# A change to a kernel

A Trainium2 kernel in raw Bass. Each change is traced through the code before it is run; then its result is given, and at the end why.

## The inputs

From the reference program:

~~~python
D_MODEL = 1024
BATCH = 1
SEQ = 1024
DEPTH = 1
HEAD_DIM = 64
ATTN_WIDTH = 3 * D_MODEL // 4
N_ATTN_HEADS = ATTN_WIDTH // HEAD_DIM
CONV_WIDTH = D_MODEL - ATTN_WIDTH
MIX_WIDTH = ATTN_WIDTH + CONV_WIDTH
IN_WIDTH = 4 * ATTN_WIDTH + 4 * CONV_WIDTH
CONV_K = 3
DILATED_PATTERNS = ((128, 1), (512, 4), (2048, 16))
BLOCK = 128
ROPE_THETA = 10000.0
NORM_EPS = 1e-6
N_MEM = 256
EPS = 1e-6
MLSTM_HEADS = 4
MLSTM_HEAD_DIM = D_MODEL // MLSTM_HEADS
MLSTM_DIM = MLSTM_HEADS * MLSTM_HEAD_DIM
MLSTM_CHUNK = 128
CONV_WIDTH_2 = 4
SGU_GROUPS = 8
SGU_GROUP_DIM = D_MODEL // SGU_GROUPS
SGU_DIM = SGU_GROUPS * SGU_GROUP_DIM
SGU_CHUNK = 128
N_BRANCH = 2
IN_WIDTHS = (2 * MLSTM_DIM, MLSTM_DIM, MLSTM_DIM, MLSTM_HEADS, MLSTM_HEADS, SGU_DIM, SGU_DIM, N_BRANCH * D_MODEL)
IN_DIM = sum(IN_WIDTHS)
SPLIT_POINTS = tuple(int(s) for s in np.cumsum(IN_WIDTHS)[:-1])
XATTN_HEADS = 4
XATTN_HEAD_DIM = D_MODEL // XATTN_HEADS
XATTN_DIM = XATTN_HEADS * XATTN_HEAD_DIM
def setup_inputs(seed=0):
    out = dict(first_inputs(seed))
    for name, value in second_inputs(seed + 1).items():
        if name != "x":
            out[name + "_2"] = value
    return out
def setup_inputs(seed=0):
    import zlib
    import numpy as np
    out = dict(_drawn_inputs(seed))
    spreads = {}
    factors = {'norm_post_g': 4.059,
     'norm_mix_g_2': 3.753,
     'b_gate_2': 8.0,
     'conv_b_2': 49.031,
     'mh_norm_g_2': 6.629,
     'sgu_norm_g_2': 8.0,
     'b_s_2': 5.117,
     'norm_x_g_2': 8.0,
     'norm_mem_g_2': 8.0,
     'norm_moe_g_2': 3.042,
     'b_rg_2': 34.19,
     'b_re_2': 19.67,
     'norm_f_g_2': 7.917}
    for name, (base, spread) in spreads.items():
        noise = np.random.default_rng([zlib.crc32(name.encode()), seed]).standard_normal(out[name].shape)
        drawn = base * np.exp(spread * noise) if base else spread * noise
        out[name] = __import__('jax').numpy.asarray(drawn.astype(out[name].dtype))
    for name, factor in factors.items():
        out[name] = (out[name] * factor).astype(out[name].dtype)
    return out
~~~

## The kernel

This version passes the check below. Parts that the changes do not touch are left out, as marked.

~~~python
import math
from contextlib import ExitStack
import numpy as np
import concourse.bass as bass
from concourse import mybir
F32 = mybir.dt.float32
F32R = mybir.dt.float32r
I32 = mybir.dt.int32
U32 = mybir.dt.uint32
ALU = mybir.AluOpType
ACT = mybir.ActivationFunctionType
AX = mybir.AxisListType.X
P = 128
D = 1024
S = 1024
KC = D // P
NT = S // P
BANK = 512
# ... lines 19 to 21 left out
AW = 768
NH = AW // HD
CW = 256
SCALE = HD ** -0.5
MH, MD, MV = 4, 256, 257
NMEM = 256
# ... lines 28 to 61 left out
    return np.ascontiguousarray(np.concatenate([c[n] for n in CONST_COLS], axis=1).astype(np.float32))
class Tally:
    def __init__(self, nc, ctx, name):
        self.sem, self.n = ctx.enter_context(nc.semaphore(name)), 0
    def inc(self, ins, by=1):
# ... lines 67 to 69 left out
class Core:
    def __init__(self, nc, io, ctx):
        self.nc, self.io, self.ctx, self.in_use = nc, io, ctx, []
# ... lines 73 to 77 left out
    def sem(self, name):
        self.in_use.append(self.nc.alloc_semaphore(name=name))
        return self.in_use[-1]
    def retire_semaphores(self, keep=()):
# ... lines 82 to 96 left out
    def __init__(self, nc, stack, name, shape, side=None):
        self.hi = stack.enter_context(nc.sbuf_tensor(f"{name}_hi", shape, F32R, side=side))
        self.lo = stack.enter_context(nc.sbuf_tensor(f"{name}_lo", shape, F32R, side=side))
HEADS_OF_CHUNK = {"vo": 2, "g": 4}
class Weights:
    def __init__(self, c, stack, tag, sources, groups, R=12, pre=KC, first=None, side=None):
        nc, tag = c.nc, f"{tag}_w"
        self.c, self.tag, self.sources, self.groups, self.R, self.pre = c, tag, sources, groups, R, pre
# ... lines 105 to 111 left out
        self.done, self.freed = c.sem(f"{tag}_done"), c.sem(f"{tag}_freed")
# ... lines 113 to 117 left out
        self.first = {i: min((g for g, x in enumerate(groups) if x[0] == i), default=0) for i in range(len(sources))}
# ... lines 119 to 121 left out
        for i in range(len(sources)):
            kinds = [x[1] for x in groups if x[0] == i]
            if kinds and kinds[0] in HEADS_OF_CHUNK:
                for k in range(KC):
                    head = k // HEADS_OF_CHUNK[kinds[0]]
                    self.by_heads[KC * i + k] = max(g for g, x in enumerate(groups) if x[0] == i and x[2] == head)
            self.counted.append(self.counted[-1] + (0 if KC * i in self.by_heads else KC - 1))
    def extend(self, stack, side=None):
# ... lines 130 to 145 left out
    def load(self, sp, q0=0, q1=None):
# ... lines 147 to 174 left out
    def prepare(self, pool, n0=0, n1=None):
        for n in range(n0, self.pre if n1 is None else n1):
            self.round_hi(pool, self.c.nc.gpsimd.tensor_copy, n)
            self.take_lo(pool, self.c.nc.gpsimd.tensor_tensor, n)
# ... lines 179 to 186 left out
    def before(self, act, g):
        if g >= len(self.groups):
            return
        copy = lambda out, in_: self.c.nc.scalar.activation(out, in_, ACT.Copy)
# ... lines 191 to 196 left out
        i, kind = self.groups[g][0:2]
# ... lines 198 to 211 left out
def by_rows(w, a, b):
    return w.rearrange("(p k) n -> p k n", k=KC)[:, :, a:b]
def by_chunks(w, a, b):
    return w.rearrange("(k p) n -> p k n", p=P)[:, :, a:b]
# ... lines 216 to 220 left out
class Banks:
    N = 4
# ... lines 223 to 231 left out
        i, kind, a, w, t = weights.groups[g]
# ... lines 233 to 241 left out
def matmul_groups(pe, weights, hT, ps, n_banks, span=None, begun=0):
# ... lines 243 to 245 left out
    for g in span or range(len(weights.groups)):
        i, kind, a, w, t = weights.groups[g]
# ... lines 248 to 268 left out
        ins.then_inc(weights.done, 1)
        yield g
def first_weights(c, stack):
    w = c.io["w_in"]
    qk_cols, v_at, g_at, c_at = 2 * AW, 2 * AW, 3 * AW, 4 * AW
# ... lines 274 to 287 stand in the diff
        sources.append(([by_rows(w, i * BANK, (i + 1) * BANK)], BANK))
    at["v"] = len(groups)
    for a, wd in ((0, BANK), (BANK, AW - BANK)):
        groups += [(len(sources), "rows", 0, wd, t) for t in range(NT)]
        sources.append(([by_rows(w, v_at + a, v_at + a + wd)], wd))
# ... lines 293 to 306 left out
    weights = Weights(c, stack, "p1", sources, groups, R=11, pre=0)
    weights.at = at
    return weights
class HeadBuffers:
    def __init__(self, c, stack):
        nc = c.nc
        with nc.sbuf_tensor("conv_z", [P, 4, S], F32) as self.conv_z:
            pass
        first = stack.enter_context(nc.sbuf_tensor("att_qk_first", [P, 2, S], F32))
        self.logc = stack.enter_context(nc.sbuf_tensor("logc", [P, S], F32))[:, :]
        self.scales = stack.enter_context(nc.sbuf_tensor("att_scales", [P, 2, BANK], F32))
        self.v_rows = stack.enter_context(nc.sbuf_tensor("att_v", [P, 2, 2 * BANK], F32))
# ... lines 319 to 324 left out
    def load_qk(self, engine, hp, q_dram, k_dram):
        b = hp % 2
        engine.dma_start(self.qk[b][:, 0, :], q_dram[hp]).then_inc(self.qk_in[b], 16)
        engine.dma_start(self.qk[b][:, 1, :], k_dram[hp]).then_inc(self.qk_in[b], 16)
# ... lines 329 to 331 left out
def memory_products(pe, weights, kT, vT, ps, n_banks, span):
    for g in span:
        i, kind, a, w, t = weights.groups[g]
# ... lines 335 to 355 left out
        ins.then_inc(weights.done, 1)
        yield g
def project_first(c, weights, hT, q_dram, k_dram, v_dram, mixT, heads, vo_dram, g_dram):
    nc, io = c.nc, c.io
    groups, at = weights.groups, weights.at
    n_vo, n_0 = at["vo"], at["q"]
    n_qk, n_v, n_c = at["v"], at["conv"], at["gate"]
# ... lines 363 to 369 stand in the diff
    n_xs, n_x, n_sq, n_gain = mixT[:, 0:2, :], mixT[:, 2:2 + SLOTS, :], mixT[:, 6, :], mixT[:, 7, :]
    m_x = n_x[:, SLOTS - TM:SLOTS, :]
    with ExitStack() as s:
# ... lines 373 to 376 left out
        rms_ready, scaled, turned = c.sem("n1_rms"), c.sem("n1_scaled"), c.sem("n1_turned")
        rounded, rest, eps_ready = c.sem("n1_rounded"), c.sem("n1_rest"), c.sem("n1_eps")
        m_ss = s.enter_context(nc.sbuf_tensor("nm_ss", [P, 3, TM], F32))
# ... lines 380 to 386 stand in the diff
        cw = s.enter_context(nc.sbuf_tensor("conv_taps", [P, 3, CW // P], F32))
        cz, v_sb = heads.conv_z, heads.v_rows
        cu = s.enter_context(nc.sbuf_tensor("conv_u", [P, S + 2], F32))
        ps = s.enter_context(nc.psum_tensor("p1_ps", [P, NB, BANK], F32))
        pt = s.enter_context(nc.psum_tensor("p1_pt", [P, 2, BANK], F32))
        qk_sb = s.enter_context(nc.sbuf_tensor("p1_qk", [P, 2, BANK // P, P], F32))
        tables_in = c.sem("rope_tables_in")
        done, freed = weights.done, weights.freed
# ... lines 395 to 400 left out
        m_junk = qk_sb[:, :, :, :].rearrange("p a j n -> p (a j n)")
# ... lines 402 to 408 stand in the diff
                def load_rows(t):
# ... lines 410 to 417 stand in the diff
                sp.dma_start(n_gain, io["norm_pre_g"].partition_broadcast(P)).then_inc(g_in, 16)
                weights.load(sp, 2, 4)
                sp.dma_start(c.small[:, P:], io["consts"][:, P:CONST_AT["cos"]]).then_inc(c.const_rest, 16)
                for t in range(TM):
                    sp.wait_ge(m_scaled, t + 1)
                    load_rows(SLOTS - TM + t)
                weights.load(sp, 4, 2 * (n_src + 1))
# ... lines 425 to 427 left out
                weights.load(sp, 2 * (n_src + 1))
                sp.wait_ge(c.const_rest, 16)
# ... lines 430 to 437 stand in the diff
                heads.load_v(sp, 0, v_dram)
            @block.gpsimd
            def _(pool):
                a = CONST_AT["cos"]
                pool.dma_start(cs[:, :], io["consts"][:, a:a + 2 * NT * 32]).then_inc(tables_in, 16)
                for j in range(CW // P):
                    with nc.allow_non_contiguous_dma(reason="a few hundred taps, once"):
# ... lines 445 to 460 stand in the diff
            def _(pe):
                def turn(g):
# ... lines 463 to 465 left out
                    for j in range(BANK // P):
                        ins = pe.transpose(pt[:, g % 2, j * P:(j + 1) * P], rot[:, g % 2, j * P:(j + 1) * P],
                                           c.const("ident"))
                    ins.then_inc(rot_turned, 1)
                def turn_rows(t):
# ... lines 471 to 475 left out
                    ins.then_inc(turned, 1)
# ... lines 477 to 482 left out
                pe.wait_ge(m_rest, TM)
# ... lines 484 to 498 left out
            def _(dve):
# ... lines 500 to 513 left out
                def rotate(g):
# ... lines 515 to 527 left out
                    dve.wait_ge(freed, n_0 + g + 1)
# ... lines 529 to 538 left out
                dve.wait_ge(m_gain_in, 16)
                for t in range(TM):
                    dve.wait_ge(m_in[t], 16)
# ... lines 542 to 549 left out
                for g in range(n_0):
# ... lines 551 to 556 left out
                    if g < n_vo:
                        half, j = (kT, g) if g < KC else (vT, g - KC)
# ... lines 559 to 569 stand in the diff
                        take_low_rows(t - 1)
                    if t == 2:
# ... lines 572 to 575 left out
                for g in range(NT - 2, n_qk - n_0):
# ... lines 577 to 590 left out
            def _(act):
                def keep(g):
                    i, t = g // NT, g % NT
                    act.wait_ge(rot_turned, g + 1)
                    if g >= 2:
                        act.wait_ge(qk_out[g % 2], 32 * (g // 2))
                    nc.scalar.activation(qk_sb[:, g % 2, :, :], pt[:, g % 2, :].rearrange("p (j n) -> p j n", j=4),
                                         ACT.Copy).then_inc(rot_kept, 1)
                    act.wait_ge(rot_kept, g + 1)
                    for a in range(2):
                        chunk = 4 * i + 2 * a
                        dst = q_dram if chunk < AW // P else k_dram
                        act.dma_start(dst[chunk % (AW // P):chunk % (AW // P) + 2, :, t * P:(t + 1) * P
                                          ].rearrange("j p n -> p j n"),
                                      qk_sb[:, g % 2, 2 * a:2 * a + 2, :]).then_inc(qk_out[g % 2], 16)
# ... lines 606 to 610 left out
                                         bias=eps[:, :]).then_inc(rms_ready, 1)
                def take_high_rows(t):
# ... lines 613 to 618 stand in the diff
                    act.wait_ge(m_in[t], 16)
                    c.astep(act, nc.scalar.activation(m_junk, m_x[:, t, :], ACT.Square, accum_out=m_ss[:, 0, t:t + 1]))
                    nc.scalar.activation(m_ss[:, 1, t:t + 1], m_ss[:, 0, t:t + 1], ACT.Sqrt, scale=1.0 / D,
                                         bias=eps[:, :]).then_inc(m_rms, 1)
                for t in range(TM):
                    act.wait_ge(m_turned, t + 1)
                    nc.scalar.activation(mnT.hi[:, :, t * P:(t + 1) * P], m_pt[t].rearrange("p (k n) -> p k n", k=KC),
                                         ACT.Copy).then_inc(m_rounded, 1)
                for g in range(n_0):
# ... lines 628 to 631 left out
                        take_high_rows(0 if g == 10 else 1)
                    if g < n_vo:
# ... lines 634 to 645 stand in the diff
                        take_high_rows(t - 1)
                    if t == 4:
                        weights.before(act, n_0)
                    if t >= 3:
                        keep(t - 3)
                take_high_rows(NT - 1)
# ... lines 652 to 659 stand in the diff
                    if g > n_qk:
                        weights.before(act, g)
                    act.wait_ge(done, g + 1)
                    if g < n_v:
# ... lines 664 to 666 left out
                        nc.scalar.activation(v_sb[:, m % 2, 0:wd], ps[:, g % NB, 0:wd], ACT.Copy).then_inc(freed, 1)
# ... lines 668 to 678 left out
                    if g < n_v:
                        act.wait_ge(freed, g + 1)
                        act.dma_start(v_rows[t, :, a:a + wd], v_sb[:, m % 2, 0:wd]).then_inc(v_out[m % 2], 16)
                    else:
                        ins.then_inc(freed, 1)
def attention(c, heads, q_dram, k_dram, v_dram, mixT, next_weights):
    nc, io = c.nc, c.io
    HALF, PAIRS = NT // 2, NH // 2
# ... lines 687 to 713 left out
    with ExitStack() as s:
# ... lines 715 to 727 left out
        turned, kept = c.sem("att_turned"), [c.sem(f"att_kept{k}") for k in range(2)]
# ... lines 729 to 742 left out
        with nc.Block() as block:
# ... lines 744 to 830 left out
            def _(dve):
# ... lines 832 to 844 left out
                def keep(n):
                    at = first_column(n)
                    dve.wait_ge(turned, 2 * n + 1)
                    if n >= RING:
                        dve.wait_ge(summed, n - RING + 1)
                    nc.vector.tensor_copy(pT[:, n % RING, 0, at:], ps_t[:, 0, at:]).then_inc(kept[0], 1)
# ... lines 851 to 876 left out
            def _(act):
# ... lines 878 to 883 left out
                def keep(n):
                    at = first_column(n)
                    act.wait_ge(turned, 2 * n + 2)
                    if n >= RING:
                        act.wait_ge(summed, n - RING + 1)
                    nc.scalar.activation(pT[:, n % RING, 1, at:], ps_t[:, 1, at:], ACT.Copy).then_inc(kept[1], 1)
# ... lines 890 to 909 left out
    sources = [([by_chunks(w, n * BANK, (n + 1) * BANK)], BANK) for n in range(2)]
    return Weights(c, stack, tag, sources, [], R=2 * KC, pre=2 * KC, side="right")
# ... lines 912 to 915 left out
        self.m_hi = stack.enter_context(nc.sbuf_tensor(f"{tag}_m_hi", [P, 2, KC, P], F32R, side="right"))
        self.ps = ps
        self.done, self.rounded, self.rest = c.sem(f"{tag}_done"), c.sem(f"{tag}_rounded"), c.sem(f"{tag}_rest")
# ... lines 919 to 930 left out
def project_out(c, tag, weights, plain, cols, src, dst, gain, hT_lo=None, post_gain=None, next_weights=None,
# ... lines 932 to 934 left out
    with ExitStack() as s:
        m_hi = begun.m_hi if begun else s.enter_context(nc.sbuf_tensor(f"{tag}_m_hi", [P, 2, KC, P], F32R, side="right"))
        x = begun.x if begun else s.enter_context(nc.sbuf_tensor(f"{tag}_x", [P, 2, D], F32, side="right"))
        xs = s.enter_context(nc.sbuf_tensor(f"{tag}_xs", [P, D], F32, side="right"))
        junk = s.enter_context(nc.sbuf_tensor(f"{tag}_junk", [P, D], F32, side="right"))
        g = s.enter_context(nc.sbuf_tensor(f"{tag}_g", [P, D], F32, side="right"))
        if post_gain is not None:
            pg = s.enter_context(nc.sbuf_tensor(f"{tag}_pg", [P, D], F32, side="right"))
        ss = s.enter_context(nc.sbuf_tensor(f"{tag}_ss", [P, 6, NT], F32, side="right"))
        eps = s.enter_context(nc.sbuf_tensor(f"{tag}_eps", [P, 1], F32, side="right"))
# ... lines 945 to 950 left out
        pt = s.enter_context(nc.psum_tensor(f"{tag}_pt", [P, D], F32))
# ... lines 952 to 954 left out
        if begun:
            done, rounded, rest, first_hi, first_lo = begun.done, begun.rounded, begun.rest, begun.first_hi, begun.first_lo
        else:
            done, rounded, rest = c.sem(f"{tag}_done"), c.sem(f"{tag}_rounded"), c.sem(f"{tag}_rest")
            first_hi, first_lo = c.sem(f"{tag}_first_hi"), c.sem(f"{tag}_first_lo")
        rms_ready, scaled, turned = c.sem(f"{tag}_rms"), c.sem(f"{tag}_scaled"), c.sem(f"{tag}_turned")
# ... lines 961 to 1105 left out
    sources = [([by_rows(w, at + n * BANK, at + (n + 1) * BANK)], BANK) for n in range(D // BANK)]
    groups = [(panel0 + n, "rows", 0, BANK, t) for n in range(D // BANK) for t in range(NT)]
# ... lines 1108 to 1110 left out
    sources, groups = [], []
    for at in (SV_AT, U_AT, GB_AT):
        a, b = row_panels(w, at, len(sources))
        sources, groups = sources + a, groups + b
# ... lines 1115 to 1129 left out
def spatial_gate(c, weights, hT, ps, yb_dram, y_out):
    nc, io = c.nc, c.io
    groups = weights.groups
    span, halves, chunks = weights.part(*SGU_PANELS)
    per = len(span) // 3
    NB = 4
    yb_t = yb_dram.rearrange("(t p) d -> t p d", p=P)
    with ExitStack() as s:
        sv = s.enter_context(nc.sbuf_tensor("sgu_v", [P, NT, D], F32))
        gb = s.enter_context(nc.sbuf_tensor("sgu_gate", [P, NB, BANK], F32))
# ... lines 1140 to 1147 left out
        done, freed = weights.done, weights.freed
# ... lines 1149 to 1244 left out
def output_gate(c, weights, hT, ps, og_dram, y_out, out):
    nc, io = c.nc, c.io
    groups = weights.groups
    span, halves, chunks = weights.part(*GATE_PANELS)
    NB = 4
# ... lines 1250 to 1255 left out
        done, freed = weights.done, weights.freed
# ... lines 1257 to 1314 left out
class FirstChunk:
    def __init__(self, c, stack):
        self.qk = stack.enter_context(c.nc.sbuf_tensor("ml_qk_first", [P, 2 * KC, P], F32, side="right"))
        self.v = stack.enter_context(c.nc.sbuf_tensor("ml_v_first", [P, MH, MV], F32, side="right"))
        stack.enter_context(c.nc.sbuf_tensor("ml_v_rest", [P, ALIGN - MH * MV % ALIGN - 4], F32, side="right"))
# ... lines 1320 to 1336 left out
    def keep(self, engine):
        for n in range(2):
            engine.dma_start(self.dram[:, n, :, :].rearrange("t h n -> h t n"),
                             self.rows(n).rearrange("h (t n) -> h t n", t=NT)).then_inc(self.kept, 16)
# ... lines 1341 to 1347 left out
def project_qkv(c, weights, hT, ps, qk_dram, v_dram, wide_rows, chunks, cols, decay, og_out):
    nc, io = c.nc, c.io
    w = io["w_in_2"]
    groups = weights.groups
    span, halves, chunks_ = weights.part(*QKV_PANELS)
    NB, NSUB, TAPS = 4, 2 * D // P, 4
# ... lines 1354 to 1357 left out
    with ExitStack() as s:
        rows = s.enter_context(nc.sbuf_tensor("ml_rows", [MH, 4, S], F32))
        m = s.enter_context(nc.sbuf_tensor("ml_m", [MH, NT + 1], F32))
        dec = s.enter_context(nc.sbuf_tensor("ml_decay", [MH, NT], F32))
        v_sb = s.enter_context(nc.sbuf_tensor("qkv_v", [P, 2, BANK], F32))
# ... lines 1363 to 1374 left out
        done, freed, if_done = weights.done, weights.freed, c.sem("if_done")
# ... lines 1376 to 1378 left out
        diffs, row_weights, turned = c.sem("ml_diffs"), c.sem("ml_weights"), c.sem("ml_turned")
# ... lines 1380 to 1558 left out
def mlstm(c, qk_dram, v_dram, v_out, wide_rows, chunks, cols, decay, og_dram, yb_dram, mT, next_weights, out, out_cols):
    nc, io = c.nc, c.io
    og_t, yb_t = og_dram.rearrange("(t p) d -> t p d", p=P), yb_dram.rearrange("(t p) d -> t p d", p=P)
    R = MD ** -0.5
    with ExitStack() as s:
# ... lines 1564 to 1599 left out
        with nc.Block() as block:
# ... lines 1601 to 1721 left out
            def _(dve):
# ... lines 1723 to 1747 left out
                def head(t, h):
                    u = MH * t + h
                    dve.wait_ge(n_done, u + 1)
                    n = p_n[:, u % 2, :]
                    if u >= 1:
                        dve.wait_ge(h_ready, u)
                    c.vstep(dve, nc.vector.tensor_scalar(den[:, 0:1], n[:, MD:MV], -1.0, cols[:, t, C_FLOOR, h:h + 1],
                                                         ALU.mult, ALU.max))
                    c.vstep(dve, nc.vector.tensor_tensor(den[:, 0:1], n[:, MD:MV], den[:, 0:1], ALU.max))
                    c.vstep(dve, nc.vector.reciprocal(den[:, 1:2], den[:, 0:1]))
                    if t >= 2 and h == 0:
                        dve.wait_ge(m_turned, t - 1)
                    nc.vector.tensor_scalar(hh[:, t % 2, h * MD:(h + 1) * MD], n[:, 0:MD], den[:, 1:2], None, ALU.mult
                                            ).then_inc(h_ready, 1)
                    if t == NT - 1:
                        return
                    dve.wait_ge(c_done, u + 1)
                    sh = st[:, h, :, :]
                    nc.vector.scalar_tensor_tensor(sh, sh, decay[:, h, t:t + 1], p_c[:, :, 0:MV], ALU.mult, ALU.add
                                                   ).then_inc(c_ready, 1)
# ... lines 1768 to 1815 left out
            def _(act):
# ... lines 1817 to 1832 left out
                def keep_mixed(t):
                    act.wait_ge(m_turned, t + 1)
                    nc.scalar.activation(mT[:, :, t * P:(t + 1) * P], p_t[:, :].rearrange("p (k n) -> p k n", k=KC),
                                         ACT.Copy).then_inc(m_kept, 1)
                def out_high(t, signal):
                    act.wait_ge(m_kept, t + 1)
                    act.wait_ge(c_done, MH * (NT - 2))
                    nc.scalar.activation(out.m_hi[:, t, :, :], mT[:, :, t * P:(t + 1) * P], ACT.Copy).then_inc(signal, 1)
# ... lines 1841 to 1866 left out
def memory_weights(c, stack, g_dram):
    sources = [([g_dram[pair]], BANK) for pair in range(2)]
    groups = [(pair, "rows", 0, BANK, t) for pair in range(2) for t in range(NT)]
    return Weights(c, stack, "p3", sources, groups, pre=4, first=4)
# ... lines 1871 to 1878 stand in the diff
    def multiply(self, pe, cols):
# ... lines 1880 to 1884 left out
def memory_attention(c, weights, hT, ps, pT, cols, begun):
    nc, groups, out_w = c.nc, weights.groups, begun.weights
# ... lines 1887 to 1893 stand in the diff
        done, freed = weights.done, weights.freed
        def tile(buffer, t):
            return buffer[:, :, t * P:(t + 1) * P]
        def head(h):
            return slice(h * NMEM, (h + 1) * NMEM)
        with nc.Block() as block:
            @block.sync
            def _(sp):
                weights.load(sp, 2)
                for q in range(2):
                    sp.wait_ge(weights.lo_done, 4 * (q + 3))
                    out_w.load(sp, q, q + 1)
                out_w.load(sp, 2)
            @block.gpsimd
            def _(pool):
                weights.take_los(pool, (KC, weights.n_chunks))
                for t in range(NT):
# ... lines 1911 to 1917 stand in the diff
                    pe.wait_ge(normed, i + 1)
# ... lines 1919 to 1925 stand in the diff
                    if g >= 2:
                        turn(g - 2)
                turn(N - 2)
                begun.multiply(pe, cols)
                turn(N - 1)
            @block.vector
            def _(dve):
                def normalize(i):
# ... lines 1934 to 1940 stand in the diff
                for g in range(N):
                    dve.wait_ge(done, g + 1)
                    c.vstep(dve, nc.vector.tensor_reduce(mx[:, 0, g, :], ps(g).rearrange("p (h m) -> p h m", h=2), AX,
                                                         ALU.max))
                    nc.vector.tensor_scalar(mx[:, 1, g, :], mx[:, 0, g, :], -R, None, ALU.mult).then_inc(maxed, 1)
                    if g >= 1:
                        normalize(g - 1)
                    if g == N - 2:
# ... lines 1949 to 1953 left out
            def _(act):
                def keep(i):
                    act.wait_ge(turned, i + 1)
                    panel, t = divmod(i, NT)
                    out = tile(pT, t)[:, MP:KC, :] if panel else tile(first, t)
                    nc.scalar.activation(out, pt[:, i % 2, :].rearrange("p (b n) -> p b n", b=MP), ACT.Copy
                                         ).then_inc(kept, 1)
                def round_hi(t):
                    act.wait_ge(moved, t + 1)
                    act.wait_ge(kept, NT + t + 1)
                    nc.scalar.activation(begun.m_hi[:, t, :, :], tile(pT, t), ACT.Copy
                                         ).then_inc(begun.rounded if t else begun.first_hi, 1)
# ... lines 1966 to 1975 stand in the diff
                        keep(g - 3)
                    if g in (N - 4, N - 3):
                        round_hi(g - N + 4)
                    weights.before(act, g + 1)
                for i in range(N - 3, N):
                    keep(i)
def load_router(c, sp, wr, bias, w_in):
    io = c.io
    with c.nc.allow_non_contiguous_dma(reason="36 columns, once"):
        sp.dma_start(wr[:, :, 0:NG], by_rows(io["w_rg_2"], 0, NG)).then_inc(w_in, 16)
        sp.dma_start(wr[:, :, NG:], by_rows(io["w_re_2"], 0, NE)).then_inc(w_in, 16)
    sp.dma_start(bias[:, 0:NG], io["b_rg_2"].partition_broadcast(P)).then_inc(w_in, 16)
    sp.dma_start(bias[:, NG:], io["b_re_2"].partition_broadcast(P)).then_inc(w_in, 16)
# ... lines 1989 to 1991 left out
            return s.enter_context(nc.sbuf_tensor(f"rt_{name}", [P] + shape, dt, side="right"))[:]
# ... lines 1993 to 2013 left out
        self.none, self.row = self.all[:, spare:spare + NE], self.all[:, spare + NE:spare + 2 * NE]
# ... lines 2015 to 2023 left out
def routed_rows(c, begun, plain, cols, src, dst, keep, gain, wr, g_cols, bias, pl, tb, expert_weights, gates,
# ... lines 2025 to 2029 left out
    weights, m_hi, rounded = begun.weights, begun.m_hi, begun.rounded
    iota32 = c.const("iota32").rearrange("p (t e) -> p t e", t=NT)
    with ExitStack() as s:
# ... lines 2033 to 2038 left out
        ps = begun.ps, s.enter_context(nc.psum_tensor("o3_ps_second", [P, 2, BANK], F32))
        pt = s.enter_context(nc.psum_tensor("o3_pt", [P, D], F32))
# ... lines 2041 to 2048 left out
    router_ready, filled, cleared, chosen, ranked, placed, tabled, slots, pre, expd = (c.sem(f"rt_{n}") for n in (
# ... lines 2050 to 2086 left out
        expert_weights.load(sp, 1, down=False)
        sp.wait_ge(first_rows, 16)
        expert_weights.load(sp, 0, up=False)
        expert_weights.load(sp, 1, up=False)
# ... lines 2091 to 2100 left out
        nc.gpsimd.tensor_copy(earlier, c.const("before")).then_inc(filled, 1)
# ... lines 2102 to 2112 left out
    def rows_pe(pe):
# ... lines 2114 to 2142 left out
        for t in range(NT):
# ... lines 2144 to 2154 left out
            multiply(t, 1, KC // 2, KC).then_inc(done, 1)
# ... lines 2156 to 2174 left out
    def rows_act(act):
        def round_hi(t):
            if t >= 2:
                act.wait_ge(done, t - 1)
            nc.scalar.activation(m_hi[:, t % 2, :, :], tile(plain, t), ACT.Copy).then_inc(rounded, 1)
        def take_columns(t):
            act.wait_ge(turned, t + 1)
            nc.scalar.activation(tile(plain, t), pt[:, :].rearrange("p (k n) -> p k n", k=KC), ACT.Copy
                                 ).then_inc(columns, 1)
        def root_of_mean(t):
            act.wait_ge(y_ready, t + 1)
# ... lines 2186 to 2192 stand in the diff
            if t >= 1:
                take_columns(t - 1)
            act.wait_ge(done, t + 1)
# ... lines 2196 to 2199 left out
    def gates_act(act):
        act.wait_ge(pre, 1)
        nc.scalar.activation(tb.e4, tb.e4, ACT.Exp).then_inc(expd, 1)
        act.wait_ge(pre, 2)
        nc.scalar.activation(tb.v2, tb.v2, ACT.Exp).then_inc(expd, 1)
# ... lines 2205 to 2208 left out
    def rows_dve(dve):
# ... lines 2210 to 2226 left out
        def select(t0, t1):
# ... lines 2228 to 2244 left out
                ins.then_inc(chosen, 1)
            for k in range(2):
# ... lines 2247 to 2253 stand in the diff
            V.tensor_copy(tb.tokrow[:, k, :, 0], c.const("tokid"))
            V.tensor_scalar(tb.tokrow[:, k, :, 1], c.const("tokid"), float(S * k), None, ALU.add)
# ... lines 2256 to 2258 left out
        for t in range(NT):
            dve.wait_ge(done, t + 1)
            dve.wait_ge(x_in[t % 2], 16 * (t // 2 + 1))
            V.tensor_tensor(x[:, t % 2, :], rows(t), x[:, t % 2, :], ALU.add).then_inc(y_ready, 1)
            if t == NT - 1:
                logits(t - 1)
                for half in range(2):
                    dve.wait_ge(*((turned, NT) if half else (turned_half, 1)))
# ... lines 2267 to 2376 left out
    def allocate(self, stack, j, up=False, down=False):
# ... lines 2378 to 2386 left out
    def load(self, sp, b, up_lo=None, down_lo=None, up=True, down=True):
# ... lines 2388 to 2403 left out
def experts(c, weights, xn, y_rows, slot_token, slot_row, n_rest, xg, x3, tail, gates, out, routing):
    nc = c.nc
    KF, HALF, RING, NB = FF // P, KC // 2 * FF, 4, NE + 1
# ... lines 2407 to 2732 left out
    nc, io = c.nc, c.io
# ... lines 2734 to 2807 left out
class Halves:
    def __init__(self, hi, lo):
# ... lines 2810 to 2816 stand in the diff
    def scratch(name, rows):
        return nc.dram_tensor(name, (rows, D), F32, kind="Internal").ap()
    x1, x2, x3, xn = (scratch(f"{n}_rows", S) for n in ("x1", "x2", "x3", "xn"))
    og, yb, y_rows = scratch("og_rows", S), scratch("yb_rows", S), scratch("y_rows", 2 * S)
    q1, k1, v1 = (nc.dram_tensor(n, shape, F32, kind="Internal").ap()
                  for n, shape in (("q1_columns", (AW // P, P, S)), ("k1_columns", (AW // P, P, S)),
                                   ("v1_rows", (S, AW))))
    qk2, v2 = (nc.dram_tensor(n, shape, F32, kind="Internal").ap()
# ... lines 2825 to 2831 stand in the diff
            return ctx.enter_context(nc.sbuf_tensor(name, shape, dt))
# ... lines 2833 to 2835 left out
        with ExitStack() as late:
            with ExitStack() as front:
                front.enter_context(nc.sbuf_tensor("right_rest", [P, ALIGN - 8], F32, side="right"))
# ... lines 2839 to 2843 left out
                with ExitStack() as left:
# ... lines 2845 to 2871 left out
                    rows.enter_context(nc.sbuf_tensor("ml_decays_rest", [P, LINE - MH * NT], F32, side="right"))
# ... lines 2873 to 2905 left out
def kernel(**inputs):
# ... lines 2907 to 2909 left out
    arrays = {}
    for name in INS:
# ... lines 2912 to 2919 stand in the diff
    build(nc, io)
    r = run(nc, [arrays], core_ids=[0])
    return r.results[0]["out"].reshape(1, S, D)
~~~

## The check

Each version is built for the chip and then run in the instruction-level simulator with its race detector on. The run must end, and the outputs must be finite and agree with the reference within bounds. A version can fail by a data race, a semaphore race, a deadlock, NaN or inf, wrong values, a read of memory that it has not written, or a refusal by the build. The simulator fills memory that was never written with NaN and refuses most reads of bytes that still belong to an earlier tile.

## Change 1, to the kernel above

~~~diff
--- before.py
+++ after.py
@@ -274,14 +274,14 @@
     sources, groups, at = [], [], {}
     for n in range(2 * D // BANK):
         groups += [(len(sources), "cols", sub * P, NMEM, 0) for sub in range(BANK // P)]
-        sources.append(([by_rows(c.io["w_xkv_2"], n * BANK, (n + 1) * BANK)], BANK))
+        sources.append(([c.io["w_xkv_panels"][n]], BANK))
     at["vo"] = len(groups)
     for n in range(D // BANK):
         groups += [(len(sources), "vo", h, BANK, m) for h in range(D // MD) for m in range(NMEM // P)]
-        sources.append(([by_chunks(c.io["w_xo_2"], n * BANK, (n + 1) * BANK)], BANK))
+        sources.append(([c.io["w_xo_panels"][n]], BANK))
     for n in range(D // BANK):
         groups += [(len(sources), "g", pair, BANK, kk) for pair in range(2) for kk in range(BANK // P)]
-        sources.append(([by_chunks(c.io["w_xq_T"], n * BANK, (n + 1) * BANK)], BANK))
+        sources.append(([c.io["w_xq_T_panels"][n]], BANK))
     at["q"] = len(groups)
     for i in range(qk_cols // BANK):
         groups += [(len(sources), "rows", 0, BANK, t) for t in range(NT)]
@@ -363,7 +363,7 @@
     n_src = groups[n_0][0]
     mem_t = io["mem_2"].rearrange("(t p) d -> t p d", p=P)
     vT, kT, mnT = (Halves(hT.hi[:, :, a:a + NMEM], hT.lo[:, :, a:a + NMEM]) for a in range(NMEM, S, NMEM))
-    TM = NMEM // P
+    TM, PAIRS = NMEM // P, 4
     v_rows = v_dram.rearrange("(t p) d -> t p d", p=P)
     x_t = io["x"].rearrange("(t p) d -> t p d", p=P)
     NB, SLOTS = 4, 4
@@ -380,7 +380,7 @@
         m_rms, m_scaled, m_turned, m_rounded, m_rest, halves_hi = (c.sem(f"nm_{n}") for n in (
             "rms", "scaled", "turned", "rounded", "rest", "halves_hi"))
         m_in, m_gain_in = [c.sem(f"nm_in{t}") for t in range(TM)], c.sem("nm_gain_in")
-        m_out = [c.sem(f"nm_out{b}") for b in range(NB)]
+        m_out = [c.sem(f"nm_out{b}") for b in range(PAIRS)]
         cs = s.enter_context(nc.sbuf_tensor("rope_cs", [P, 2 * NT * 32], F32))
         rot = s.enter_context(nc.sbuf_tensor("rope_rot", [P, 2, BANK], F32))
         rb = s.enter_context(nc.sbuf_tensor("rope_b", [P, BANK], F32))
@@ -402,7 +402,17 @@
         m_gain = rot[:, :, :].rearrange("p a n -> p (a n)")
         m_pt = pn[:, :], pt[:, :, :].rearrange("p a n -> p (a n)")
         def staged(g):
-            return v_sb[:, g % NB // 2, g % 2 * BANK:(g % 2 + 1) * BANK]
+            u = g - n_vo
+            return cz[:, u // 2 % PAIRS, u % 2 * BANK:(u % 2 + 1) * BANK]
+        def stored(u):
+            return m_out[u % PAIRS], 16 * (u // PAIRS + 1)
+        def evict(engine, copy, g):
+            u = (g - n_vo) // 2
+            engine.wait_ge(done, g + 1)
+            engine.wait_ge(freed, g)
+            if u >= PAIRS:
+                engine.wait_ge(*stored(u - PAIRS))
+            copy(staged(g), ps[:, g % NB, :]).then_inc(freed, 1)
         with nc.Block() as block:
             @block.sync
             def _(sp):
@@ -410,8 +420,6 @@
                     sp.dma_start(n_x[:, t % SLOTS, :], x_t[t]).then_inc(x_in[t % SLOTS], 16)
                 sp.dma_start(m_x[:, 0, :], mem_t[0]).then_inc(m_in[0], 16)
                 sp.dma_start(c.const("ident"), c.const_dram("ident")).then_inc(c.const_in, 16)
-                sp.dma_start(m_x[:, 1, :], mem_t[1]).then_inc(m_in[1], 16)
-                sp.dma_start(m_gain, io["norm_mem_g_2"].partition_broadcast(P)).then_inc(m_gain_in, 16)
                 weights.load(sp, 0, 2)
                 for t in range(SLOTS - TM):
                     load_rows(t)
@@ -430,8 +438,8 @@
                 for b in range(2):
                     sp.wait_ge(qk_out[b], 32 * (n_qk - n_0) // 2)
                     sp.wait_ge(v_out[b], 16 * (n_v - n_qk) // 2)
-                for b in range(NB):
-                    sp.wait_ge(m_out[b], 16 * (n_0 - n_vo) // NB)
+                for u in range((n_0 - n_vo) // 2 - PAIRS, (n_0 - n_vo) // 2):
+                    sp.wait_ge(*stored(u))
                 sp.wait_ge(conv_done, CW // P)
                 heads.load_qk(sp, 0, q_dram, k_dram)
                 sp.dma_start(heads.logc, c.const_dram("logc")).then_inc(heads.logc_in, 16)
@@ -445,16 +453,16 @@
                         pool.dma_start(cw[:, :, j:j + 1],
                                        io["conv_w"][:, j * P:(j + 1) * P].rearrange("j (c o) -> c j o", o=1)
                                        ).then_inc(tables_in, 16)
-                for g in range(n_vo, n_0):
+                for u in range((n_0 - n_vo) // 2):
+                    g = n_vo + 2 * u
                     i, kind, a, wd, t = groups[g]
-                    panel = i - groups[n_vo if kind == "vo" else n_0 - 1][0] + (kind == "g")
                     if kind == "vo":
-                        row = (2 * a + t) * P
-                        dst = vo_dram[row:row + P, panel * BANK:(panel + 1) * BANK]
+                        dst = vo_dram[i - groups[n_vo][0], :, 2 * a:2 * a + 2, :]
                     else:
-                        dst = g_dram[a, :, BANK // P * panel + t, :]
-                    pool.wait_ge(freed, g + 1)
-                    pool.dma_start(dst, staged(g)).then_inc(m_out[g % NB], 16)
+                        k = BANK // P * (i - n_src + 2) + t
+                        dst = g_dram[a, :, k:k + 2, :]
+                    pool.wait_ge(freed, g + 2)
+                    pool.dma_start(dst, cz[:, u % PAIRS, :].rearrange("p (k n) -> p k n", k=2)).then_inc(stored(u)[0], 16)
                 pool.wait_ge(weights.lo_done, KC * (n_src + 1))
                 weights.take_los(pool, (KC * (n_src + 1), weights.n_chunks))
             @block.tensor
@@ -559,11 +567,8 @@
                         dve.wait_ge(halves_hi, g + 1)
                         nc.vector.tensor_tensor(half.lo[:, j, :], ps[:, g % NB, 0:NMEM], half.hi[:, j, :].bitcast(F32),
                                                 ALU.subtract).then_inc(freed, 1)
-                    elif groups[g][1] == "g":
-                        dve.wait_ge(done, g + 1)
-                        dve.wait_ge(freed, g)
-                        dve.wait_ge(m_out[g % NB], 16 * ((g - n_vo) // NB))
-                        nc.vector.tensor_copy(staged(g), ps[:, g % NB, :]).then_inc(freed, 1)
+                    elif g % 2:
+                        evict(dve, nc.vector.tensor_copy, g)
                 for t in range(2, NT):
                     scale_rows(t)
                     if t >= 3:
@@ -613,6 +618,8 @@
                     act.wait_ge(turned, t + 1)
                     nc.scalar.activation(hT.hi[:, :, t * P:(t + 1) * P], pn[:, :].rearrange("p (k n) -> p k n", k=KC),
                                          ACT.Copy).then_inc(rounded, 1)
+                act.dma_start(m_gain, io["norm_mem_g_2"].partition_broadcast(P)).then_inc(m_gain_in, 16)
+                act.dma_start(m_x[:, 1, :], mem_t[1]).then_inc(m_in[1], 16)
                 act.wait_ge(eps_ready, 1)
                 c.astep(act, nc.scalar.activation(ss[:, 1, 0:1], eps[:, :], ACT.Sqrt))
                 for t in range(TM):
@@ -634,12 +641,8 @@
                         half, j = (kT, g) if g < KC else (vT, g - KC)
                         act.wait_ge(done, g + 1)
                         nc.scalar.activation(half.hi[:, j, :], ps[:, g % NB, 0:NMEM], ACT.Copy).then_inc(halves_hi, 1)
-                    elif groups[g][1] == "vo":
-                        act.wait_ge(done, g + 1)
-                        if g - n_vo >= NB:
-                            act.wait_ge(m_out[g % NB], 16 * ((g - n_vo) // NB))
-                        act.wait_ge(freed, g)
-                        nc.scalar.activation(staged(g), ps[:, g % NB, :], ACT.Copy).then_inc(freed, 1)
+                    elif g % 2 == 0:
+                        evict(act, lambda out, in_: nc.scalar.activation(out, in_, ACT.Copy), g)
                 for t in range(2, NT):
                     measure_rows(t)
                     if t >= 3:
@@ -652,8 +655,6 @@
                 for g in range(NT - 3, n_qk - n_0):
                     weights.before(act, n_0 + g + 1)
                     keep(g)
-                for b in range(NB):
-                    act.wait_ge(m_out[b], 16 * (n_0 - n_vo) // NB)
                 act.wait_ge(freed, n_qk)
                 for g in range(n_qk, len(groups)):
                     i, kind, a, wd, t = groups[g]
@@ -1871,8 +1872,8 @@
 class LastOutStart:
     def __init__(self, c, stack, w):
         nc = c.nc
-        sources = [([by_chunks(w, n * BANK, (n + 1) * BANK)], BANK) for n in range(2)]
-        self.weights = Weights(c, stack, "o3", sources, [], R=2 * KC, pre=KC, first=KC, side="right")
+        self.weights = Weights(c, stack, "o3", [([w[n]], BANK) for n in range(2)], [], R=2 * KC, pre=KC + 3, first=KC + 3,
+                               side="right")
         self.m_hi = stack.enter_context(nc.sbuf_tensor("o3_m_hi", [P, 2, KC, P], F32R, side="right"))
         self.ps = stack.enter_context(nc.psum_tensor("o3_ps_first", [P, 2, BANK], F32, side="right"))
         self.rounded, self.first_hi, self.first_lo = c.sem("o3_rounded"), c.sem("o3_first_hi"), c.sem("o3_first_lo")
@@ -1887,7 +1888,7 @@
     N, NB, MP, R = len(groups), 4, BANK // P, MD ** -0.5
     with ExitStack() as s:
         first = s.enter_context(nc.sbuf_tensor("xa_first", [P, MP, S], F32))
-        pr = s.enter_context(nc.sbuf_tensor("xa_p", [P, 3, BANK], F32))
+        pr = s.enter_context(nc.sbuf_tensor("xa_p", [P, 2, BANK], F32))
         mx = s.enter_context(nc.sbuf_tensor("xa_max", [P, 4, N, 2], F32))
         pt = s.enter_context(nc.psum_tensor("xa_pt", [P, 2, BANK], F32))
         maxed, normed, turned, kept, moved = (c.sem(f"xa_{n}") for n in ("maxed", "normed", "turned", "kept", "moved"))
@@ -1911,7 +1912,7 @@
                     pool.wait_ge(kept, t + 1)
                     pool.wait_ge(done, NT + t + 1)
                     nc.gpsimd.tensor_copy(tile(pT, t)[:, 0:MP, :], tile(first, t)).then_inc(moved, 1)
-                    out_w.prepare(pool, t, t + 1)
+                    out_w.prepare(pool, out_w.pre * t // NT, out_w.pre * (t + 1) // NT)
             @block.tensor
             def _(pe):
                 def turn(i):
@@ -1919,7 +1920,7 @@
                     if i >= 2:
                         pe.wait_ge(kept, i - 1)
                     for b in range(MP):
-                        ins = pe.transpose(pt[:, i % 2, b * P:(b + 1) * P], pr[:, i % 3, b * P:(b + 1) * P],
+                        ins = pe.transpose(pt[:, i % 2, b * P:(b + 1) * P], pr[:, i % 2, b * P:(b + 1) * P],
                                            c.const("ident"))
                     ins.then_inc(turned, 1)
                 for g in matmul_groups(pe, weights, hT, ps, NB, begun=2):
@@ -1934,7 +1935,7 @@
                     dve.wait_ge(freed, i + 1)
                     c.vstep(dve, nc.vector.reciprocal(mx[:, 3, i, :], mx[:, 2, i, :]))
                     for h in range(2):
-                        ins = nc.vector.tensor_scalar(pr[:, i % 3, head(h)], pr[:, i % 3, head(h)], mx[:, 3, i, h:h + 1],
+                        ins = nc.vector.tensor_scalar(pr[:, i % 2, head(h)], pr[:, i % 2, head(h)], mx[:, 3, i, h:h + 1],
                                                       None, ALU.mult)
                     ins.then_inc(normed, 1)
                 weights.take_first_los(dve)
@@ -1966,10 +1967,10 @@
                 weights.before(act, 0)
                 for g in range(N):
                     act.wait_ge(maxed, g + 1)
-                    if g >= 3:
-                        act.wait_ge(turned, g - 2)
+                    if g >= 2:
+                        act.wait_ge(turned, g - 1)
                     for h in range(2):
-                        ins = nc.scalar.activation(pr[:, g % 3, head(h)], ps(g)[:, head(h)], ACT.Exp,
+                        ins = nc.scalar.activation(pr[:, g % 2, head(h)], ps(g)[:, head(h)], ACT.Exp,
                                                    bias=mx[:, 1, g, h:h + 1], scale=R, accum_out=mx[:, 2, g, h:h + 1])
                     ins.then_inc(freed, 1)
                     if g >= 3:
@@ -2186,7 +2187,7 @@
             c.astep(act, nc.scalar.activation(junk[:, :], x[:, t % 2, :], ACT.Square, accum_out=ss[:, 0, t:t + 1]))
             nc.scalar.activation(ss[:, 1, t:t + 1], ss[:, 0, t:t + 1], ACT.Sqrt, scale=1.0 / D, bias=eps[:, :]
                                  ).then_inc(rms_ready, 1)
-        for n in range(KC, 2 * KC):
+        for n in range(weights.pre, 2 * KC):
             weights.round_hi(act, lambda out, in_: nc.scalar.activation(out, in_, ACT.Copy), n)
         act.wait_ge(eps_ready, 1)
         for t in range(NT):
@@ -2247,7 +2248,7 @@
                 V.scalar_tensor_tensor(d2[:, k, at, 0, :], bc(c.const("tokid")[:, at], NE), 1.0, tb.both[:, k, at, :],
                                        ALU.add, ALU.mult)
             V.tensor_copy(d2[:, 1, at, 1, :], oh2)
-        for n in range(KC, 2 * KC):
+        for n in range(weights.pre, 2 * KC):
             weights.take_lo(dve, V.tensor_tensor, n)
         V.memset(eps[:, :], EPS).then_inc(eps_ready, 1)
         for k in range(2):
@@ -2810,7 +2811,7 @@
         self.hi, self.lo = hi, lo
 INS = ["x", "norm_pre_g", "w_in", "conv_w", "w_out", "norm_post_g", "mem_2", "norm_mix_g_2", "w_in_2", "b_gate_2",
        "b_if_2", "conv_w_2", "conv_b_2", "mh_norm_g_2", "sgu_norm_g_2", "b_s_2", "w_out_2", "norm_x_g_2",
-       "norm_mem_g_2", "w_xkv_2", "w_xo_2", "norm_moe_g_2", "w_rg_2", "b_rg_2", "w_re_2", "b_re_2", "w1_2",
+       "norm_mem_g_2", "norm_moe_g_2", "w_rg_2", "b_rg_2", "w_re_2", "b_re_2", "w1_2",
        "w3_2", "w2_2", "norm_f_g_2"]
 WHOLE = {"norm_pre_g", "w_in", "conv_w", "w_out", "norm_post_g", "norm_f_g_2"}
 def build(nc, io):
@@ -2825,7 +2826,7 @@
                for n, shape in (("qk2_columns", (NT, P, 2 * KC, P)), ("v2_rows", (S, D))))
     ext_rows = nc.dram_tensor("left_over_rows", (NEXTRA * P, 2), I32, kind="Internal").ap()
     score_w = nc.dram_tensor("memory_score_weights", (2, P, KC, BANK), F32, kind="Internal").ap()
-    value_w = scratch("memory_value_weights", D)
+    value_w = nc.dram_tensor("memory_value_weights", (2, P, KC, BANK), F32, kind="Internal").ap()
     with ExitStack() as ctx:
         c = Core(nc, io, ctx)
         def table(name, shape, dt=I32):
@@ -2912,8 +2913,11 @@
         a = np.asarray(inputs[name])
         arrays[name] = np.ascontiguousarray(a if name in WHOLE else a[0])
     arrays["w_s_T"] = np.ascontiguousarray(np.asarray(inputs["w_s_2"])[0].transpose(0, 2, 1))
-    arrays["w_xq_T"] = np.ascontiguousarray(
-        np.asarray(inputs["w_xq_2"])[0].reshape(P, KC, D).transpose(2, 1, 0).reshape(D, D))
+    wq, wkv, wo = (np.asarray(inputs[n])[0] for n in ("w_xq_2", "w_xkv_2", "w_xo_2"))
+    wq_T = wq.reshape(P, KC, D).transpose(2, 1, 0).reshape(D, D)
+    arrays["w_xkv_panels"] = np.ascontiguousarray(wkv.reshape(P, KC, 2 * D // BANK, BANK).transpose(2, 0, 1, 3))
+    for name, w in (("w_xo_panels", wo), ("w_xq_T_panels", wq_T)):
+        arrays[name] = np.ascontiguousarray(w.reshape(KC, P, D // BANK, BANK).transpose(2, 1, 0, 3))
     arrays["consts"] = shape_constants()
     io = {n: nc.dram_tensor(n, a.shape, mybir.dt.from_np(a.dtype), kind="ExternalInput").ap() for n, a in arrays.items()}
     io["out"] = nc.dram_tensor("out", (S, D), F32, kind="ExternalOutput").ap()
~~~

### Trace

1. The hunks in order.
- Weights: `w_xkv`, `w_xo`, `w_xq_T` come from host-packed panels.
- `PAIRS = 4`; `m_out` still holds four semaphores.
- `staged(g)` moves from `v_sb` to `cz`; `stored(u)` and `evict` are new.
- The `m_gain` and `m_x[:, 1]` loads move from sync to scalar.
- Sync's closing wait uses `stored(u)`.
- The pool queue stores pairs of groups.
- Vector evicts odd groups, scalar even ones.
- Scalar's `m_out` loop before the v groups is removed.
- `LastOutStart` takes `pre=KC + 3`.
- `pr` shrinks from 3 slots to 2.
- `value_w` becomes `(2, P, KC, BANK)`; the host arrays follow.

2. Do the panels hold the same numbers? `wkv.reshape(P, KC, 4, 512).transpose(2, 0, 1, 3)` puts row `p*KC + k` at `[n, p, k]`, as `by_rows` did. `w.reshape(KC, P, 2, 512).transpose(2, 1, 0, 3)` puts row `k*P + p` at `[n, p, k]`, as `by_chunks` did. Each panel is `[P, KC, BANK]`. The numbers match.

3. Group counts. The "cols" groups number 4 × 4 = 16, so `n_vo` = 16. "vo" gives 2 × 4 × 2 = 16 and "g" gives 2 × 2 × 4 = 16, so `n_0` = 48. Pairs u run 0 to 15. A pair starts at an even g; in "vo" it holds t = 0 and 1, in "g" it holds kk = 0, 1 or 2, 3. No pair crosses a kind.

4. Are the store addresses right? For "vo", the old row `(2 * a + t) * P` becomes chunk `2*a + t` of `vo_dram[panel]`, and the slice `2 * a:2 * a + 2` covers both. For "g", `i - n_src + 2` is 0 or 1 and `k` is 0, 2, 4 or 6. Source and destination are both `[P, 2, 512]`. `LastOutStart` then reads `w[n]` in that layout. The call that passes it is left out, but value weights stored this way fit it.

5. Eviction by hand. g = 16: scalar waits `done` 17 and `freed` 16, writes `cz[:, 0, 0:512]`, making `freed` 17. g = 17: vector waits `freed` 17, writes the second half, making 18. The pool waits `freed` 18 and stores u = 0 with `m_out[0]`. g = 24, u = 4: `stored(0)` asks for `m_out[0]` ≥ 16 before slot 0 is rewritten. g = 46, u = 15: `stored(11)` asks for `m_out[3]` ≥ 48. Each semaphore has one store in flight at a time, because the next store of the slot follows this wait through `freed`. Final values are 64 each, which sync's loop over u = 12 to 15 asks for. The ring itself is sound, and the chain on `freed` keeps the increments serial.

6. Could the alternation on vector and scalar deadlock? The waits go forward only: g needs `freed` g from the other engine's previous group. The work of lines 551–556 and 628–631 is left out; nothing printed closes a cycle.

7. The moved loads. Scalar issues `m_gain` and `m_x[:, 1]` at its start. `dve.wait_ge(m_gain_in, 16)` and the `m_in[t]` waits guard their readers, and sync reloads slot 3 only after `m_scaled` 2. Scalar can issue DMA. These are ordered.

8. The removed scalar loop: `for b in range(NB): act.wait_ge(m_out[b], ...)`. It kept scalar's v copies into `v_sb` behind stores that read `v_sb`. The stores now read `cz`, so `v_sb` no longer needs it. Who needs it now?

9. `cz` is `heads.conv_z`, `[P, 4, S]`, and the four slots `cz[:, u % PAIRS, :]` cover it entirely. This function's convolution stage uses it: sync waits `conv_done` before `heads.load_qk` refills those bytes, since `conv_z` was released before `att_qk_first` was allocated. The convolution must fill it after the staging use, in groups from `n_c` on. The exact writing statement is in a left-out stretch (577–590 or 668–678).

10. Does anything order that write after stores u = 12 to 15 have read `cz`? Their completions are `m_out` 64. `evict` waits at most for 48. The pool only issues: its next lines are `pool.wait_ge(weights.lo_done, ...)` and `take_los`. Sync does wait for 64, but only near its end, followed by its own wait on `conv_done`; the convolution cannot depend on what comes after that.

11. Could an unprinted, untouched line wait on `m_out`? The old total was 8 stores per semaphore, 128; the new total is 64. An unaltered wait for the old total would never be met, so the ordering would have no sound home there. The remaining scalar line, `act.wait_ge(freed, n_qk)`, says the evictions and the qk groups are done, not that the stores have read the bytes. The Trainium skill's DMA page states that a transfer's data is settled only once its full semaphore increment has arrived, so issue order on the pool queue helps nothing. The suspicion stands: DMA reads of `cz` against the convolution's writes, unordered.

12. How late is the write? The 32 qk groups and the v groups come between, so the bytes will almost surely be safe in time. The values would be right, yet no semaphore makes the order.

13. `pr` with two slots. Scalar at g waits `turned` ≥ g − 1, so turn(g − 2) has read the slot. PE does turn(g − 2) after group g; it needs `normed` g − 1, from vector iteration g − 1, and `kept` ≥ g − 3, from scalar iteration g − 1. At g = 15, turn(13) comes in the loop. No cycle. Pool reads and tensor reads of `pr` are matched by `normed` and `turned`.

14. `pre` = 11: `11 * t // 8` gives 0, 1, 2, 4, 5, 6, 8, 9, 11, covering 0 to 10 once, and both later loops start at `weights.pre`. Ring `R=2 * KC` = 16 holds all chunks. `out_w.load(sp, 2)` brings the rest. The internals behind `first=KC + 3` are left out. `pr` takes one slot less; the space behind `first=KC + 3` is not summed here.

15. Weighing: layouts, ring, alternation and `pr` hold on the printed lines. The one open place is `cz`, whose last four stores are awaited only by sync while the convolution refills it. A race detector that follows semaphores should report this first; the residual doubt is the unprinted convolution writer. A data race is the forecast.

Verdict before the run: it fails with a data race (chance of passing: 29 in 100).

### Result

The version failed with a data race.

~~~text
RaceCondition: Single-core race (core 0)
WRITE(conv_z) without proper synchronization with prior op READ(conv_z) that updates nm_out0 to 64, but this WRITE only waited on nm_out0 >= 48. The prior op is SDMA packets on SWDGE queue 0 (qPoolDynamic) engines 0,1,2,3,4,5,6,7,8,9,10,11,12,13,14,15 (#15 on engine 0).
Prior Instruction I-192 :  PL DMACopy wait:S[p1_w_freed]>=42 out=[dt.float32@memory_score_weights_set+2048:[[4096, 128], [1, 1024]]] in=[dt.float32@conv_z_set:[[4096, 128], [1, 1024]]] queue=qPoolDynamic mode=Copy oob_is_err=True cce_op=AluOpType.bypass single_packet=False ant_dge_precooked=False  update:S[nm_out0]+=16
Current Instruction I-4440 : ACT Activation wait:S[p1_w_done]>=89 out=[dt.float32@conv_z_set:[[4096, 128], [1, 512]]] in=[dt.float32@p1_ps_set:[[2048, 128], [1, 512]], 0, 1, 0] func=ActivationFunctionType.Copy  update:S[p1_w_freed]++1
~~~

## Trying a fix

Step 10 found this: I-192's `nm_out0` reaches 64, and I-4440, waiting `p1_w_done` 89, is scalar's copy at g = 88, or `n_v`. Scalar must await `stored(12)` through `stored(15)` there; the v groups, which write `v_sb`, need no such wait.

~~~diff
--- before.py
+++ after.py
@@ -661,4 +661,7 @@
                     if g > n_qk:
                         weights.before(act, g)
+                    if g == n_v:
+                        for u in range((n_0 - n_vo) // 2 - PAIRS, (n_0 - n_vo) // 2):
+                            act.wait_ge(*stored(u))
                     act.wait_ge(done, g + 1)
                     if g < n_v:
~~~

All four slots are awaited at 64, their full total, before scalar's first convolution write. The pool queue issues the last store after `freed` 48, far below `n_qk`, so the wait closes no cycle. Any vector write to `cz` likely follows scalar's copies through `freed`. The main risk is a second fault that this stop hid, likely in the unprinted handling of `pre=KC + 3` and `first=KC + 3`; a pass remains more likely. Chance of passing: 77 in 100.

The patched version passed the check.

The pass confirms that the race is gone. The patch cures it and keeps the change whole; the v copies still need not await the stores. It makes the first convolution copy, which writes half of slot 0, await all four slots, which is more than that copy alone needs. Where the deleted loop stood would also serve. The forecast's order of vector writes guesses at left-out lines; the patched version was not run on a chip.

## Why change 1 failed

The Trainium skill's DMA page gives the rule: only the full completion count shows that a transfer has finished, so an eviction count cannot stand for the reads of a store. Before the change, staged stores read `v_sb`, and scalar's deleted loop guarded that buffer. A chip has no such order either: a late store could send convolution values into the score weights; this was not run.

The trace in hindsight. The forecast was right, by the real cause; steps 9 to 11 decided it.

Step 12 is false in "the 32 qk groups": 1536 // 512 = 3 panels by 8 is 24. Step 13 is false in "Pool reads and tensor reads of `pr`": Pool copies `first`; `pr` is read by the vector engine and transposed by PE.

Step 9 rested on a left-out writer; the message settles it as a scalar activation at group 88. Step 9 is false in "in groups from `n_c` on": group 88 is `n_v`, which is `at["conv"]`, while `n_c` is `at["gate"]`. Step 11's doubt about an unseen wait is settled: none that scalar made reached 64. Steps 6 and 14 rested partly on left-out lines; the patched version, with those lines of the change kept, passed.

To carry over. When DMA stores read a buffer that a later stage overwrites, check that the overwrite is ordered, by its own engine's wait or through another engine's, after the last stores' full completion counts; a wait on the copies into the staging buffer does not show that the stores have read it.
